# A change to a kernel

A Trainium2 kernel in Tile. Each change is traced through the code before it is run; then its result is given, and at the end why.

## The inputs

From the reference program:

~~~python
D_MODEL = 1024
BATCH = 1
SEQ = 256
DEPTH = 2
GRID_W = 64
CTX_LEN = 256
EPS = 1e-6
F32 = jnp.float32
D_MIX = D_MODEL
N_MIXERS = 4
D_GROUP = D_MIX // N_MIXERS
HY_ORDER = 2
HY_HEADS = 4
HY_SHORT = 3
HY_EMB = 33
HY_BANDS = (HY_EMB - 1) // 2
HY_FFN = 64
HY_TARGET = 1e-2
HY_FAST_PCT = 0.3
HY_SLOW_PCT = 1.5
GM_CHUNK = 128
GM_HEADS = 4
CV_WIDTH = 31
CV_GROUPS = 4
MLA_HEADS = 4
MLA_NOPE = 64
MLA_ROPE = 32
MLA_V = 64
MLA_Q_RANK = 192
MLA_KV_RANK = 128
ROPE_BASE = 10000.0
ATTN_BLOCK = 128
N_EXPERTS = 16
N_EXPERT_GROUPS = 4
EXPERTS_PER_GROUP = N_EXPERTS // N_EXPERT_GROUPS
TOP_K = 2
GROUP_SCORE_TOPK = 2
D_EXPERT = 512
HY_COLS = (HY_ORDER + 1) * D_GROUP
GM_COLS = 2 * D_GROUP
CV_COLS = 2 * D_GROUP
MQ_COLS = MLA_Q_RANK
MKV_COLS = MLA_KV_RANK + MLA_ROPE
HY_OFF = 0
GM_OFF = HY_OFF + HY_COLS
CV_OFF = GM_OFF + GM_COLS
MQ_OFF = CV_OFF + CV_COLS
MKV_OFF = MQ_OFF + MQ_COLS
IN_COLS = MKV_OFF + MKV_COLS
kernel_name = "hybrid_hymba_flow_block"
~~~

The reference program's inputs, by name, type and shape:

~~~text
x: float32 [1, 256, 1024]
c: float32 [1, 1024]
ctx: float32 [1, 256, 1024]
c_ctx: float32 [1024]
ada_w: float32 [2, 1024, 6144]
ada_b: float32 [2, 6144]
norm1_g: float32 [2, 1024]
norm2_g: float32 [2, 1024]
w_in: float32 [2, 1024, 2144]
hy_short_w: float32 [2, 3, 768]
hy_short_b: float32 [2, 768]
hy_f_w1: float32 [2, 33, 64]
hy_f_b1: float32 [2, 64]
hy_f_freq: float32 [2, 64]
hy_f_w2: float32 [2, 64, 64]
hy_f_b2: float32 [2, 64]
hy_f_w3: float32 [2, 64, 1024]
hy_bias: float32 [2, 2, 256]
gm_ln_g: float32 [2, 256]
gm_ln_b: float32 [2, 256]
gm_ws: float32 [2, 4, 128, 128]
gm_bs: float32 [2, 4, 128]
cv_dw_w: float32 [2, 31, 256]
cv_dw_b: float32 [2, 256]
cv_ln_g: float32 [2, 256]
cv_ln_b: float32 [2, 256]
mla_qa_norm: float32 [2, 192]
w_uq: float32 [2, 192, 384]
mla_kva_norm: float32 [2, 128]
w_ukv: float32 [2, 128, 512]
mix_norm_g: float32 [2, 1024]
w_out: float32 [2, 1024, 1024]
w_router: float32 [1024, 16]
router_bias: float32 [16]
exp_w_gate: float32 [2, 16, 1024, 512]
exp_w_up: float32 [2, 16, 1024, 512]
exp_w_down: float32 [2, 16, 512, 1024]
final_norm_g: float32 [1024]
~~~

## The kernel

This version passes the check below. Parts that the changes do not touch are left out, as marked.

~~~python
import math
from contextlib import ExitStack
import numpy as np
import concourse.bass as bass
import concourse.tile as tile
from concourse import mybir
from concourse._compat import with_exitstack
F32 = mybir.dt.float32
F32R = mybir.dt.float32r
I32 = mybir.dt.int32
AF = mybir.ActivationFunctionType
OP = mybir.AluOpType
AX = mybir.AxisListType
ET = mybir.EngineType
PSUM = bass.MemoryType.PSUM
DRAM = bass.MemoryType.DRAM
D = 1024
L = 256
NE = 16
EPS = 1e-6
CH = 2048
RING = 2
ARING = 3
WIDE, WIDER = (3, 4), (4, 0)
BANKS = {"tp": 1, "md": 1, "pj": 2, "sc": 2, "ob": 2}
ORDER = (0, 1, 6, 7, 4, 5, 2, 3)
MANUAL = {ET.PE}
SLOTS = (24, 24)
BLK = 64
QSCALE = 1.0 / math.sqrt(96.0)
TWO_PI_HI = 6.28125
TWO_PI_LO = 2.0 * math.pi - 6.28125
MAGIC = 12582912.0
PI_IN = 3.1415925
T_CONST, T_CONST2 = 9.0, 17.0
T_X = (14.3, 15.8, 22.0, 23.5)
T_ADA = (7.5, 13.0, 20.5, 26.0, 29.0, 32.0, 38.0, 41.0)
def _offsets(parts):
    at, out = 0, {}
    for name, n in parts:
        out[name] = (at, n)
        at += n
    return out, at
CONST, NCONST = _offsets([
# ... lines 45 to 48 left out
NFIRST, NLATE = CONST["df"][0], CONST["di"][0]
FCONST, NFCONST = _offsets([("kx0", 256), ("ki0", 256), ("dec", 512)])
PAR, NPAR = _offsets([
# ... lines 52 to 55 left out
FPAR, NFPAR = _offsets([("fq", 1), ("b1", 1), ("b2", 1), ("w1", 64), ("w2", 64), ("pad", 125), ("zt", 256),
                        ("w3", 1024)])
MISC, NMISC = _offsets([("ct", 256), ("n1g", 16), ("n2g", 16), ("adab", 192), ("wr", 256), ("rb", 16)])
PIECES = [["ckv", "mix", "cq0", "cva0", "cvb0", "hv0", "hx0", "hx1", "cva1", "cvb1", "hx2", "hx3", "gmu0",
# ... lines 60 to 62 left out
RANKS = [(7, 2, 2, 1, 3, 4, 2, 8), (4, 4, 2, 1, 2, 6, 4, 8)]
TURNS = [4 * (p % 4) + 3 - p // 4 for p in range(NE)]
class Loom:
    def __init__(self):
        self.t, self.tasks, self.events, self.spent = 0.0, [], {}, 0.0
    def add(self, gen, rank):
        self.tasks.append([rank, len(self.tasks), gen, self.t, None])
    def fire(self, name, delay=0.0):
        self.events[name] = self.t + self.spent + delay
# ... lines 72 to 100 left out
def hybrid_block_kernel(ctx: ExitStack, tc: tile.TileContext, xin, const, fconst, par, fpar, misc, fng,
                        ada, win, wout, exps, out, dump=None, upto=99):
    nc = tc.nc
    P = 128
    kc = ctx.enter_context(tc.tile_pool(name="kc", bufs=1))
    ring = ctx.enter_context(tc.tile_pool(name="ring", bufs=1))
    psp = ctx.enter_context(tc.tile_pool(name="psp", bufs=1, space=PSUM))
    drp = ctx.enter_context(tc.tile_pool(name="drp", bufs=1, space=DRAM))
    def right(name, bufs=1):
        return tc.tile_pool(name=name, bufs=bufs, side="right")
    def bank(tag="tp"):
        return psp.tile([P, 512], F32, name="b_" + tag, tag=tag, bufs=BANKS[tag])
    class Ring:
        def __init__(self, pool, size, tag=None):
            self.pool, self.size, self.tag, self.users = pool, size, tag, []
        def next(self, n):
            self.users.append(n)
            if self.tag is None:
                return self.pool[(len(self.users) - 1) % self.size]
            return self.pool.tile([P, CH], F32, name="w", tag=self.tag, bufs=self.size)
    class Stream:
        def __init__(self, *rings):
            self.rings = list(rings)
            self.plan, self.held = [], {}
            self.emitted = self.taken = 0
            self.released = {-1}
        def pump(self, most=1 << 30):
            while self.emitted < len(self.plan) and most:
# ... lines 129 to 141 left out
                self.emitted += 1
        def take(self, *spec):
            assert self.plan[self.taken] == spec, (self.plan[self.taken], spec)
            self.taken += 1
            return self.held.pop(self.taken - 1)
        def done(self, n=1, skip=0):
            held = [i for i in range(self.taken) if i not in self.released]
            self.released.update(held[skip:skip + n])
            self.pump()
    def source(kind, l, a):
        if kind == "ada":
            return ada[l * 24 + a]
        if kind == "win":
            return win[l, :, a * CH:min((a + 1) * CH, 17 * D)]
        if kind == "wout":
            return wout[l * 4 + a]
        return exps[l * NE * 6 + a]
    main = Stream(Ring(ring, RING, "w"))
# ... lines 160 to 167 left out
    def mm(out_, lhsT, rhs, **kw):
        n = 1
        for d in rhs.shape[1:]:
            n *= d
        cols = lhsT.shape[1]
        tiles = (4 if cols <= 32 else 2 if cols <= 64 else 1) if "tile_position" in kw else 1
        if lhsT.dtype == F32:
            loom.spent += max(n * 4 / 2400.0, 0.21) / tiles
        else:
            loom.spent += max(n / 2400.0, 0.06)
        nc.tensor.matmul(out_, lhsT=lhsT, rhs=rhs, **kw)
    def transpose(out_, in_, idn):
        loom.spent += 0.215
        nc.tensor.transpose(out_, in_, idn)
    def open_wide(name, size, mods_too=True):
        main.rings.append(Ring(ctx_wide.enter_context(tc.tile_pool(name=name, bufs=size)), size, "w"))
        if mods_too:
            main.rings.append(Ring(ring, ARING, "m"))
        main.pump()
    def close_wide():
        del main.rings[1:]
        ctx_wide.close()
    ctx_wide, late_ctx = ExitStack(), ExitStack()
    cst = kc.tile([P, NCONST], F32, name="cst")
    msc = kc.tile([P, NMISC], F32, name="msc")
    def C(name, a=0, b=None):
        at, n = CONST[name]
        return cst[:, at + a:at + (n if b is None else b)]
    def MS(name, a=0, b=None):
        at, n = MISC[name]
        return msc[:, at + a:at + (n if b is None else b)]
    ident = C("ident")
    ones = C("ones")
    mT = [kc.tile([P, 6, 8, 2], F32, name=f"mT{l}") for l in range(2)]
    half = kc.tile([P, 1], F32, name="half")
    nc.gpsimd.memset(half, -0.5)
    def inv_sqrt(pool, src, n, tag):
        r = pool.tile([P] + list(src.shape[1:]), F32, name=tag)
        nc.vector.tensor_scalar(r, src, 1.0 / n, EPS, op0=OP.mult, op1=OP.add)
        nc.gpsimd.tensor_tensor(r, r, half.to_broadcast(list(r.shape)) if len(r.shape) == 2 else
                                half[:, None, :].to_broadcast(list(r.shape)), op=OP.pow)
        return r
    rr = {"n": 0}
    def copy(dst, src):
        rr["n"] += 1
        if rr["n"] % 2:
            nc.scalar.activation(dst, src, AF.Copy)
        else:
            nc.vector.tensor_copy(dst, src)
    rowp = ctx.enter_context(tc.tile_pool(name="rowp", bufs=2))
    rp = ctx.enter_context(tc.tile_pool(name="rp", bufs=1))
    def mod_cols(l, a):
# ... lines 220 to 227 left out
        r = rowp.tile([P, L], F32, name="rows")
# ... lines 229 to 233 left out
        at = l * 96 + a * 4
        nc.vector.tensor_tensor(mT[l][:, v, 2 * i:2 * i + 2].rearrange("p q c -> p (q c)"), b[:, :4],
                                MS("adab", at, at + 4), op=OP.add)
    def mod_first():
        for a, t in zip(ada_first, T_ADA):
            yield ("at", t)
            yield from mod_cols(0, a)
            loom.fire(f"mod{a}", 0.5)
    def mod_rest():
        yield "h"
        for l, cols in ((0, ada_rest), (1, ada_first + ada_rest)):
            for a in cols:
                yield from mod_cols(l, a)
                yield 4.0
    def bcast(v, h, c):
        b = bank("ob")
        for q in range(4):
            nc.tensor.matmul(b[:, q * P:(q + 1) * P], lhsT=v[:, 4 * h + q, c:c + 1].to_broadcast([P, P]), rhs=ident,
                             start=True, stop=True)
        return b
    hbuf = drp.tile([512, D], F32, name="hbuf")
    ybuf = drp.tile([1024, D], F32, name="ybuf")
    kbuf = drp.tile([P, 5, 512], F32, name="kbuf")
    xres = {}
    fcs = {}
    def spectra(l, slot, KS):
        fs, w3 = fcs[f"fs{l}"], fcs[f"w3{l}"]
        def sine(src, b0):
            a = slot("sna")
            n = a[:64, L:]
            a = a[:64, :L]
            nc.vector.tensor_scalar(a, src, fs[:64, b0:b0 + 1], fs[:64, 0:1], op0=OP.add, op1=OP.mult)
            nc.vector.tensor_scalar(n, a, 1.0 / (2.0 * math.pi), MAGIC, op0=OP.mult, op1=OP.add)
            nc.vector.tensor_scalar(n, n, -MAGIC, None, op0=OP.add)
            nc.vector.scalar_tensor_tensor(a, n, -TWO_PI_HI, a, op0=OP.mult, op1=OP.add)
            nc.vector.scalar_tensor_tensor(a, n, -TWO_PI_LO, a, op0=OP.mult, op1=OP.add)
            nc.vector.tensor_scalar(a, a, PI_IN, -PI_IN, op0=OP.min, op1=OP.max)
            nc.scalar.activation(n, a, AF.Sin)
            return n
# ... lines 273 to 317 left out
        def spectrum(i, mat, src):
            b = bank("sc")
            for tt in range(2):
                mm(b, lhsT=mat(tt), rhs=src[tt].rearrange("p o c -> p (o c)"), start=(tt == 0), stop=(tt == 1))
            nc.vector.tensor_mul(KS[i], b, rn)
# ... lines 323 to 336 left out
    def mix(l):
        T = 4 if l == 0 else 2
        N = T * P
        S = N // L
        with ExitStack() as mctx:
# ... lines 342 to 348 left out
            def slot(name):
                return sl.tile([P, 512], F32, name=name, tag="sl")
            def seg(ap, w=L):
                return ap.rearrange("p (s t) -> p s t", t=w)
            pr = pp.tile([P, NPAR], F32, name="pr")
            def R(name, a=0, b=None):
                at, n = PAR[name]
                return pr[:, at + a:at + (n if b is None else b)]
            KS = [pp.tile([P, 512], F32, name=f"KS{i}") for i in range(5)]
            xs = []
            loom.events.clear()
            if l == 0:
                for t in range(4):
                    xres[t] = xp.tile([P, D], F32, name=f"x{t}")
                fs = [slot("fs") for _ in range(2)]
                w3 = [wp.tile([P, D], F32, name="w3", tag="wh") for _ in range(2)]
                fc = wp.tile([P, D], F32, name="fc", tag="wl")
# ... lines 366 to 390 left out
                def late_loads():
                    yield ("at", 33.0)
                    zero = slot("zero")
                    nc.gpsimd.memset(zero, 0.0)
                    nc.gpsimd.dma_start(ybuf.rearrange("(p r) (a d) -> p (r a) d", p=P, d=512),
                                        zero[:, None, :].to_broadcast([P, 16, 512]))
                    main.pump()
                    nc.sync.dma_start(pr, par[l])
                    nc.sync.dma_start(cst[:, NLATE:], const[:, NLATE:])
# ... lines 400 to 405 left out
            hh = hp.tile([P, 8, 512], F32R, name="hh", tag="hh")
            hl = hp.tile([P, 8, 512], F32R, name="hl", tag="hl")
            def rms(x):
                st = sm.tile([P, 2, 6], F32, name="st2")
                for h in range(2):
                    nc.vector.bn_stats(st[:, h], x[:, h * 512:(h + 1) * 512])
                mv = sm.tile([P, 2], F32, name="mv2")
                nc.vector.bn_aggr(mv, st)
                m = sm.tile([P, 1], F32, name="ms")
                nc.vector.scalar_tensor_tensor(m, mv[:, 0:1], mv[:, 0:1], mv[:, 1:2], op0=OP.mult, op1=OP.add)
                return inv_sqrt(sm, m, 1.0, "r1")
            def norm():
                ss = sm.tile([P, 4, 2], F32, name="ss", bufs=1)
                for t in range(4):
# ... lines 420 to 424 left out
                    else:
                        for h in range(2):
                            nc.scalar.activation(slot("junk"), src[h], AF.Square, accum_out=ss[:, t, h:h + 1])
                        s1 = sm.tile([P, 1], F32, name="s1")
# ... lines 429 to 439 left out
                aT = sm.tile([P, 8, 2], F32, name="aT", bufs=1)
# ... lines 441 to 476 left out
            def split(src, n=D):
                if l == 0:
                    wh = wp.tile([P, D], F32R, name="wh", tag="wh")
                    wl = wp.tile([P, D], F32R, name="wl", tag="wl")
                else:
                    ws = wp.tile([P, 2, D], F32R, name="ws", tag="ws")
                    wh, wl = ws[:, 0], ws[:, 1]
                nc.scalar.activation(wh[:, :n], src, AF.Copy)
                nc.gpsimd.tensor_tensor(wl[:, :n], src, wh[:, :n].bitcast(F32), op=OP.subtract)
                return wh, wl
            def mm3(dst, lhs, rhs, first, last, shared=False):
                for i, (a, b_) in enumerate(((0, 0), (1, 0), (0, 1))):
                    mm(dst, lhsT=lhs[a], rhs=rhs[b_], start=first and i == 0, stop=last and i == 2,
                       skip_group_check=shared)
# ... lines 491 to 509 left out
            def tok_bcast(r, g, width):
                b = bank()
                for t in range(width // P):
                    mm(b[:, t * P:(t + 1) * P], lhsT=r[:, g, t:t + 1].to_broadcast([P, P]), rhs=ident,
                       start=True, stop=True)
                return b
# ... lines 516 to 521 left out
            def into(t_, n):
                def f(b):
                    nc.scalar.activation(t_[:, :n], b[:, :n], AF.Copy)
                return f
            def short(i):
                def f(b):
                    zt = slot("zc")
                    z = seg(zt[:, :N])
                    p = seg(b[:, :N])
                    nc.scalar.activation(z, p, AF.Identity, bias=R("hsb", i, i + 1),
                                         scale=R("hsw", i * 3 + 1, i * 3 + 2))
                    nc.vector.scalar_tensor_tensor(z[:, :, 1:], p[:, :, :L - 1], R("hsw", i * 3, i * 3 + 1),
                                                   z[:, :, 1:], op0=OP.mult, op1=OP.add)
                    nc.vector.scalar_tensor_tensor(z[:, :, :L - 1], p[:, :, 1:], R("hsw", i * 3 + 2, i * 3 + 3),
                                                   z[:, :, :L - 1], op0=OP.mult, op1=OP.add)
                    zc[i] = zt
                return f
            def gate_a(i):
                def f(b):
                    gl = sm.tile([P, S, L + 30], F32, name="gl", bufs=2)
                    nc.gpsimd.memset(gl[:, :, 0:15], 0.0)
                    nc.gpsimd.memset(gl[:, :, L + 15:L + 30], 0.0)
                    nc.scalar.activation(gl[:, :, 15:L + 15], seg(b[:, :N]), AF.Copy)
                    gates[i] = gl
                return f
            def gate_b(i):
                def f(b):
                    sg = slot("sg")
                    nc.scalar.activation(sg[:, :N], b[:, :N], AF.Sigmoid)
                    gl = gates[i]
                    nc.gpsimd.tensor_tensor(gl[:, :, 15:L + 15], gl[:, :, 15:L + 15], seg(sg[:, :N]), op=OP.mult)
                    act_ = slot("cacc")
                    ac = seg(act_[:, :N])
                    nc.vector.tensor_scalar(ac, gl[:, :, 0:L], R("cvw", i * 31, i * 31 + 1), R("cvb", i, i + 1),
                                            op0=OP.mult, op1=OP.add)
                    cacc[i] = act_
                    gates[i] = ac, gl
                    loom.fire(f"gate{i}", 2.0)
                return f
            def taps(i):
                yield f"gate{i}"
                ac, gl = gates[i]
                for j in range(1, 31):
                    nc.vector.scalar_tensor_tensor(ac, gl[:, :, j:j + L], R("cvw", i * 31 + j, i * 31 + j + 1),
                                                   ac, op0=OP.mult, op1=OP.add)
                    if j % 2 == 0:
                        yield 2.0 if l == 0 else 1.2
                loom.fire(f"cvb{i}", 1.0)
            def gelu_u(i):
                def f(b):
                    g = slot("gu")
                    nc.scalar.activation(g[:, :N], b[:, :N], AF.Gelu_apprx_tanh)
                    gu[i] = g
                return f
# ... lines 576 to 623 left out
            def attention():
# ... lines 625 to 660 left out
                def qproj(m, n):
                    b = bank()
                    mm(b[:, :n], lhsT=R("uq", m * P, (m + 1) * P), rhs=cq0[:, :n], start=True, stop=False)
                    mm(b[:, :n], lhsT=R("uq", 512 + m * P, 512 + (m + 1) * P)[:64], rhs=mixs[:64, :n],
                       start=False, stop=True)
                    return b
# ... lines 667 to 683 left out
                def unit(s, h, qt):
# ... lines 685 to 693 left out
                    mx = sm.tile([P, 3], F32, name="mx", bufs=6)
# ... lines 695 to 738 left out
            def hyena():
# ... lines 740 to 742 left out
                for o in range(2):
# ... lines 744 to 754 left out
                    Y = {}
                    def KB(i):
                        return KS[i][:, o * L:(o + 1) * L][:, None, :].to_broadcast([P, S, L])
                    for m in range(2):
                        U = []
# ... lines 760 to 817 left out
            def conv_norm():
                yield "cv0"
                yield "cv1"
                yield from group(2, [cacc[0], cacc[1]])
            def spatial():
                yield "gv1"
                vn = []
                for m in range(T // 2):
                    v2 = slot("vn")
                    nc.scalar.activation(v2, vb[m], AF.Gelu_apprx_tanh)
                    for t in range(2):
                        v = v2[:, t * L:(t + 1) * L]
                        st = sm.tile([P, 6], F32, name="st")
                        nc.vector.bn_stats(st, v)
                        mv = sm.tile([P, 2], F32, name="mv")
# ... lines 833 to 855 left out
            def group(g, ys):
                r = yield from tok_inv([[(y, P, N) for y in ys]], L, "ry")
                b = tok_bcast(r, 0, N)
                for i in range(2):
                    if dump is not None:
                        dump(f"raw{l}_{g}_{i}", ys[i][:, :N])
                    y = slot("y32")
                    nc.vector.scalar_tensor_tensor(y[:, :N], ys[i][:, :N], R("mixg", 2 * g + i, 2 * g + i + 1), b[:, :N],
                                                   op0=OP.mult, op1=OP.mult)
                    ys32[2 * g + i] = y
                yield 1.5
# ... lines 867 to 886 left out
            if l == 0:
                yh = hp.tile([P, 8, 512], F32R, name="yh", tag="hh")
                yl = hp.tile([P, 8, 512], F32R, name="yl", tag="hl")
            else:
                y2 = hp.tile([P, 16, N], F32R, name="y2", tag="hh")
# ... lines 892 to 898 left out
            if l:
                hp2 = ctx_wide.enter_context(tc.tile_pool(name="hx", bufs=1))
                hx = [hp2.tile([P, T, D], F32R, name=n) for n in ("hxh", "hxl")]
                hx.append(hp2.tile([P, T, 4, BLK], F32R, name="ohf"))
                hf2 = hp.tile([P, 2, CH], F32, name="hf2", tag="hl")
                hf = hf2[:, 0].rearrange("p (t d) -> p t d", t=T)
            def spare():
                if l:
                    w2 = hp.tile([P, 2, CH], F32, name="w2", tag="hh")
                    main.rings += [Ring(wp, 2, "ws"), Ring([w2[:, 0], w2[:, 1]], 2)]
                    main.pump()
# ... lines 910 to 915 left out
    def four_onehots(dst, pd, g):
        for t in range(dst.shape[1]):
            nc.vector.tensor_tensor(dst[:, t], C("iota")[:, None, :BLK].to_broadcast([P, 4, BLK]),
                                    pd[:, t].rearrange("p (i r) -> p i r", r=4)[:, :, 3 - g:4 - g].to_broadcast([P, 4, BLK]),
                                    op=OP.is_equal)
    def four_fetch(dst, hx, oh, parts):
        T = oh.shape[1]
        for q in parts:
            b = bank("ob")
            for k in range(2):
                at = (2 * q + k) * P
                for i in range(2 * T):
                    nc.tensor.matmul(b[:, k * 256:(k + 1) * 256], lhsT=hx[i % 2][:, i // 2, at:at + P],
                                     rhs=oh[:, i // 2].rearrange("p i s -> p (i s)"), start=(i == 0), stop=(i == 2 * T - 1))
            copy(dst[q // 2][:, q % 2 * 2:q % 2 * 2 + 2].rearrange("p k i s -> p (k i s)"), b)
    def project(l, T, S, yh, yl, split, mm3, hx, hf, hp, spare):
        N = T * P
        V = nc.vector
        with ExitStack() as pctx:
            sb = pctx.enter_context(right(f"sb{l}"))
            ar = sb.tile([P, 8, 2], F32, name="ar")
# ... lines 937 to 940 left out
            wra = sb.tile([P, S, 8, 32], F32, name="wra")
            sw = sb.tile([P, S, 16], F32, name="sw")
# ... lines 943 to 949 left out
            a2, s2 = [[sb.tile([P, D], F32, name=f"{n}{c}") if l == 0 else xres[2 + i] for c in range(S)]
                      for i, n in enumerate(("a2", "s2"))]
            ssq = sb.tile([P, T, 4], F32, name="ssq")
            lg = bank("md")
            if hf is None:
                hf = sb.tile([P, T, D], F32, name="hf")
            def after(q, bs_, g1):
                qs = slice(q * L, (q + 1) * L)
                for t in range(T):
                    o = sb.tile([P, L], F32, name="o", bufs=2)
                    V.tensor_mul(o, bs_[t // 2][:, (t % 2) * L:(t % 2 + 1) * L], g1[:, t // 2])
                    (nc.gpsimd if t % 2 and q < 3 else V).tensor_tensor(xres[t][:, qs], xres[t][:, qs], o, op=OP.add)
                    nc.scalar.activation(sb.tile([P, L], F32, name="junk"), xres[t][:, qs], AF.Square,
# ... lines 963 to 965 left out
                for j in range(2):
# ... lines 967 to 970 left out
                    hk = sb.tile([P, N], F32, name="hk", tag="hk", bufs=2)
# ... lines 972 to 978 left out
            def rt(name, *shape, pool=sb):
                return pool.tile([P, 4] + list(shape), F32, name=name, tag=name)[:, :T]
            late = None
            for q in range(4):
                w = main.take("wout", l, q)
                bs_ = [bank(("pj", "sc")[q % 2]) for _ in range(T // 2)]
                g1 = sb.tile([P, S, L], F32, name="g1", bufs=2)
# ... lines 986 to 1018 left out
            lgs = sb.tile([P, N], F32, name="lgs", tag="hk", bufs=2)
# ... lines 1020 to 1062 left out
            M = rt("M", 16)
# ... lines 1064 to 1097 left out
            else:
                bf = bank("sc")
                for t in range(T):
                    q = sb.tile([P, BLK], F32, name="oh0", bufs=3)
                    V.tensor_scalar(q, C("iota2", 0, BLK), pd[:, t, TURNS[0]:TURNS[0] + 1], None, op0=OP.is_equal)
# ... lines 1103 to 1109 left out
            if l == 0:
                g = sb.tile([P, 512], F32, name="g0", tag="hk", bufs=2)
                nc.scalar.activation(g, bf, AF.Copy)
            b = bank()
            for t in range(T):
                for k in range(2):
                    q = sb.tile([P, P], F32, name="q1h", tag="q1h", bufs=4)
# ... lines 1117 to 1119 left out
            idx = rp.tile([P, 33], I32, name="idx", tag="idx")
# ... lines 1121 to 1123 left out
            gc = rp.tile([P, 2, 16], F32, name="gc", tag="gc")
# ... lines 1125 to 1127 left out
            if l == 0:
                h0 = rp.tile([P, 8, BLK], F32, name="h0", tag="h0")
# ... lines 1130 to 1138 left out
            cnt = rp.tile([P, 16], I32, name="cnt", tag="cnt")
            V.tensor_copy(cnt, b2[:, :16])
            if dump is not None:
                dump(f"sc{l}", sc.rearrange("p t e -> p (t e)"))
                dump(f"gw{l}", gw.rearrange("p t e -> p (t e)"))
                dump(f"M{l}", Mf)
        return dict(cnt=cnt, idx=idx, gc=gc, pd=pd, pk=pk, rk=rk, hx=hx, h0=h0)
    def to_index(dst, src, n, w, pool):
        e = pool.tile([P, w], F32, name="ixe")
        nc.vector.tensor_scalar(e[:n], src, 0.0, 1e6, op0=OP.is_equal, op1=OP.mult)
        nc.vector.scalar_tensor_tensor(dst, src, -1.0, e[:n], op0=OP.add, op1=OP.add)
    sT = kc.tile([P, 8, 32], F32, name="sT")
    xp = ctx.enter_context(tc.tile_pool(name="xp", bufs=1))
    def moe(l, cnt, idx, gc, pd, pk, rk, hx, h0):
        T = 4 if l == 0 else 2
        N = T * P
        S = N // L
        V = nc.vector
        with ExitStack() as mctx:
            ep = mctx.enter_context(right(f"ep{l}"))
            ew = mctx.enter_context(right(f"ew{l}", 2))
            if l == 0:
                G = [ep.tile([P, D], F32, name=f"G{i}") for i in range(2)]
                Y = [ep.tile([P, D], F32, name=f"Y{i}") for i in range(3)]
                HE = [ep.tile([P, 8, P], F32, name=f"HE{i}") for i in range(2)]
                for g in G + Y:
                    nc.gpsimd.memset(g, 0.0)
            def fill(g, ix):
                nc.gpsimd.indirect_dma_start(out=g, out_offset=None, in_=hbuf[:, :],
                                             in_offset=bass.IndirectOffsetOnAxis(ap=ix, axis=0),
                                             bounds_check=N - 1, oob_is_err=False)
            def count(e):
                return nc.values_load(cnt[0:1, e:e + 1], engines=[ET.Pool], min_val=0, max_val=N)
            def gather(p):
                e = TURNS[p]
                with tc.If(count(e) > BLK) as branch:
                    fill(G[p % 2], idx[:, e:e + 1])
                with branch.Else():
                    fill(G[p % 2][:BLK], idx[:BLK, e:e + 1])
            if l == 0:
                fill(G[1], idx[:, TURNS[1]:TURNS[1] + 1])
                with tc.If(count(TURNS[0]) > BLK):
                    fill(Y[2][BLK:], idx[:BLK, 32:33])
                gather(2)
            if WIDER[l]:
                open_wide(f"wider{l}", WIDER[l], False)
            if l == 0:
                g2 = [ep.tile([P, D], F32, name=f"g2{c}") for c in range(S)]
            else:
                g2f = ep.tile([P, 512], F32, name="g2f")
# ... lines 1189 to 1201 left out
            def onehot(e, cols, off=None):
                qs = []
                for t in range(T):
                    q = ew.tile([P, cols.shape[1]], F32R if l else F32, name=f"oh{t}", tag=f"oh{t}", bufs=1)
                    if off is None:
                        V.tensor_scalar(q, cols, pd[:, t, e:e + 1], None, op0=OP.is_equal)
                    else:
                        V.tensor_scalar(q, cols, off, pd[:, t, e:e + 1], op0=OP.add, op1=OP.is_equal)
                    qs.append(q)
                return qs
            def to_slots(h, b):
                copy(h.rearrange("p k s -> p (k s)"), b)
            def fetch(oh):
                h = rp.tile([P, 8, BLK], F32, name="hO", tag="h0")
                for j in range(4):
                    b = bank("ob")
                    for k in range(2):
                        at = (2 * j + k) * P
                        for i in range(2 * T):
                            nc.tensor.matmul(b[:, k * 256:(k + 1) * 256], lhsT=hx[i % 2][:, i // 2, at:at + P],
                                             rhs=oh[i // 2], start=(i == 0), stop=(i == 2 * T - 1))
                    copy(h[:, 2 * j:2 * j + 2], b.rearrange("p (k s) -> p k s", s=256)[:, :, :BLK])
                return h
            def turn(g, s0, n, tag="hE", part=None, h=None):
                if h is None:
                    h = ew.tile([P, 8, n], F32, name=tag, tag=tag, bufs=2 if tag == "hE" else 1)
# ... lines 1228 to 1237 left out
                return h
            def mm_in(w, h, s0=0, tag="pj"):
                b = bank(tag)
                for k in range(8):
                    for j in range(2):
                        at = (k % 2) * D + j * 512
                        x = h[k // 4][:, k % 4] if isinstance(h, list) else h[:, k, s0:s0 + BLK]
                        nc.tensor.matmul(b[64 * j:64 * j + 64], lhsT=x,
                                         rhs=w[k // 2][:, at:at + 512],
                                         start=(k == 0), stop=(k == 7), tile_position=(0, 64 * j))
                return b
            def act(b, gate, more=""):
                a = AM[bool(more) ^ turn_ % 2] if l else ew.tile([P, 512], F32, name="am", tag="am" + more, bufs=1)
                nc.scalar.activation(a[64:], b[:64], AF.Silu)
                V.scalar_tensor_tensor(a[64:], a[64:], gate[64:], b[64:], op0=OP.mult, op1=OP.mult)
                return a
            def spin(a, more="", aT=None):
                b = bank()
                for f in range(4):
                    nc.tensor.transpose(b[:, f * 64:(f + 1) * 64], a[64:, f * P:(f + 1) * P], ident[64:, 64:])
                if l:
                    aT = AT[turn_ % 2]
                elif aT is None:
                    aT = ew.tile([P, 4, 64], F32, name="aTe", tag="aTe" + more, bufs=1 if more else 2)
                copy(aT.rearrange("p f s -> p (f s)"), b[:, :256])
                return aT
            def mm_out(w, aT, b=None, between=None):
                b = bank("ob") if b is None else b
                for f in range(4):
                    if f == 2 and between:
                        between()
                    for j in range(2):
                        at = (f % 2) * D + j * 512
                        nc.tensor.matmul(b[64 * j:64 * j + 64], lhsT=aT[:, f, :], rhs=w[4 + f // 2][:, at:at + 512],
                                         start=(f == 0), stop=(f == 3), tile_position=(0, 64 * j))
                return b
            def rows(b, y):
                nc.scalar.activation(y[:, :512], b[:64], AF.Copy)
                V.tensor_copy(y[:, 512:], b[64:])
            def scatter(y, ix):
                nc.gpsimd.indirect_dma_start(out=ybuf[:2 * N, :],
                                             out_offset=bass.IndirectOffsetOnAxis(ap=ix, axis=0),
                                             in_=y, in_offset=None, bounds_check=2 * N - 1, oob_is_err=False)
            def spread(oh, tag="ohT"):
                b = bank("md")
                for t in range(T):
                    if l:
                        for j in range(2):
                            nc.tensor.matmul(b[64 * j:64 * j + 64, t * P:(t + 1) * P], lhsT=oh[t][:, :BLK].bitcast(F32),
                                             rhs=ident, start=True, stop=True, tile_position=(0, 64 * j))
                    else:
                        nc.tensor.transpose(b[:, t * P:(t + 1) * P], oh[t], ident)
                o = OT[((tag == "ohT1" and last) + turn_) % 3] if l else ew.tile([P, N], F32R, name=tag, tag=tag, bufs=1)
                nc.scalar.activation(o, b[:, :N], AF.Copy)
                return o
            def scale(oh, tag):
                b = bank("ob")
                for t in range(T):
                    for j in range(2):
                        nc.tensor.matmul(b[64 * j:64 * j + 64], lhsT=oh[t][:, :BLK],
                                         rhs=g2[t // 2][:, j * 512:(j + 1) * 512],
                                         start=(t == 0), stop=(t == T - 1), tile_position=(0, 64 * j))
                u = ew.tile([P, 512], F32, name="u", tag=tag, bufs=1)
                nc.scalar.activation(u, b, AF.Copy)
                return u
            def parts(b, tag="go", u=None):
                yf = u
                if l:
                    yf = ew.tile([P, 512], F32, name="yf", tag="yf", bufs=1)
                V.tensor_mul(yf, b, g2f if l else u)
                st = ST[((tag == "go" and last) + turn_) % 2] if l else ew.tile([P, D], F32R, name="st", tag=tag, bufs=1)
                for h in range(2):
                    a, o = slice(64 * h, 64 * h + 64), slice(64 - 64 * h, 128 - 64 * h)
                    cs = slice(h * 512, (h + 1) * 512)
                    nc.scalar.activation(st[a, cs], yf[a], AF.Copy)
                    V.tensor_tensor(st[o, cs], yf[a], st[a, cs].bitcast(F32), op=OP.subtract)
                return st
            def add(*blocks, only=None):
                for t in range(T) if only is None else only:
                    for h in range(2):
                        cs = slice(h * 512, (h + 1) * 512)
                        b = bank("ob")
                        for i, (st, ohT) in enumerate(blocks):
                            nc.tensor.matmul(b, lhsT=ohT[:, t * P:(t + 1) * P], rhs=st[:, cs],
                                             start=(i == 0), stop=(i == len(blocks) - 1))
                        V.tensor_tensor(xres[t][:, cs], b, xres[t][:, cs], op=OP.add)
            def block(e, w, h, gate, oh, ix, y):
                if local(e):
                    ohT = spread(oh, "ohT1")
                u = scale(oh, "u1") if l == 0 and local(e) else None
                b = mm_out(w, spin(act(mm_in(w, h, tag="md"), gate, "1"), "1"))
                if local(e):
                    add((parts(b, u=u), ohT))
                else:
                    rows(b, y[:BLK])
                    scatter(y[:BLK], ix)
            def overflow(e, w, cv, start, y):
                off = ew.tile([P, 1], F32, name="off", tag="off")
                V.memset(off, float(start))
                def another():
                    cols = C("iota2", 0, P * (1 + l))
                    b = bank()
                    for t in range(T):
                        for k in range(2):
                            q = ew.tile([P, P], F32, name="q1h", tag="q1h")
                            V.tensor_scalar(q, cols[:, :P], off, pk[:, t, k:k + 1], op0=OP.add, op1=OP.is_equal)
                            nc.tensor.matmul(b[:, :3], lhsT=q, rhs=rk[k][:, t, :, e],
                                             start=(t == 0 and k == 0), stop=(t == T - 1 and k == 1))
                    gate = ew.tile([P, 1], F32, name="gate", tag="gate")
                    V.tensor_copy(gate, b[:, 2:3])
                    oh = onehot(e, cols, off) if local(e) else None
                    ix = ew.tile([BLK, 2], I32, name="ixo", tag="ixo")
                    if l:
                        h = fetch(oh)
                    else:
                        to_index(ix, b[:BLK, :2], BLK, 2, ew)
                        nc.gpsimd.memset(y[BLK:], 0.0)
                        fill(y[BLK:], ix[:, 0:1])
                        h = turn(y, BLK, BLK, "hO")
                    block(e, w, h, gate, oh, ix[:, 1:2], y)
                    V.tensor_scalar(off, off, float(BLK), None, op0=OP.add)
                if l == 0:
                    with tc.For_i(start, cv, BLK):
                        another()
                else:
                    another()
                    with tc.If(cv > start + BLK):
                        another()
            if l == 0:
                last_h = HE[0].rearrange("p k s -> p (k s)")
                pairs = [(G[0], Y[0]), (G[1], last_h), (Y[2], Y[0]), (last_h, G[0])]
            def load(t):
                for k, y in enumerate(pairs[t]):
                    nc.sync.dma_start(y, ybuf[k * N + t * P:k * N + (t + 1) * P, :])
            def collect(t):
                y, z = pairs[t]
                nc.gpsimd.tensor_tensor(y, y, z, op=OP.add)
                V.tensor_mul(y, y, g2[t // 2])
                V.tensor_add(xres[t], xres[t], y)
                if t < 2:
                    load(t + 2)
            def local(e):
                return l or e == TURNS[-1]
            def third():
                p3 = ew.tile([P, 4, 2], F32, name="p3", tag="p3", bufs=1)[:, :T]
                V.tensor_scalar(p3, pk, float(-P), None, op0=OP.add)
                b = bank()
                for t in range(T):
                    for k in range(2):
                        q = ew.tile([P, P], F32, name="q1h", tag="q1h")
# ... lines 1388 to 1390 left out
                ix = ep.tile([BLK, 32], I32, name="ix3")
                to_index(ix, b[:BLK, :32], BLK, 32, ew)
                g = ep.tile([P, 16], F32, name="g3")
                V.tensor_copy(g[BLK:], b[:BLK, 32:48])
                return ix, g
            PE_ = {ET.PE}
            engs = [ET.PE, ET.DVE, ET.Activation] + ([] if l else [ET.Pool, ET.SP])
            h = h0
            w = aT = owed = None
            for p, e in enumerate(TURNS if l == 0 else []):
                last = p == NE - 1
                if 0 < p < NE - 2:
                    gather(p + 2)
                cv = nc.values_load(cnt[0:1, e:e + 1], engines=engs, min_val=0, max_val=N)
                pw, w = w, [main.take("exp", l, 6 * e + q) for q in range(6)]
                pT, aT = aT, ew.tile([P, 4, 64], F32, name="aTe", tag="aTe")
                prev = bank("sc") if p else None
                def leave():
                    y, ix = Y[(p - 1) % 3], idx[:, 16 + TURNS[p - 1]:17 + TURNS[p - 1]]
                    rows(prev, y[:BLK])
                    with tc.If(count(TURNS[p - 1]) > BLK) as branch:
                        scatter(y, ix)
                    with branch.Else():
                        scatter(y[:BLK], ix[:BLK])
                if last:
                    with tc.manual_schedule(engines=PE_):
                        mm_out(pw, pT, prev)
                    leave()
                    for t in range(2):
                        load(t)
                    oh = onehot(e, C("iota2", 0, P))
                    u = scale(oh, "u")
                Z = Y[(p + 1) % 3]
                if p == 2:
                    gates()
                with tc.manual_schedule(engines=PE_):
                    b0 = mm_in(w, h)
                    if p == 0:
                        ix3, g3 = third()
                    a0 = act(b0, gc[:, 0, e:e + 1])
                    if last:
                        ohT = spread(oh)
                def before(more=None):
                    got = []
                    def between():
                        spin(a0, aT=aT)
                        if more:
                            got.append(spin(more, "1"))
                    if not last:
                        for j in range(2):
                            turn(G[(p + 1) % 2], 0, P, part=j, h=HE[(p + 1) % 2])
                    if p and not last:
                        mm_out(pw, pT, prev, between)
                    else:
                        between()
                    return got
                with tc.If(count(e) > P):
                    fill(Z[BLK:], ix3[:, e:e + 1])
                with tc.If(cv > BLK) as branch:
                    with tc.manual_schedule(engines={ET.PE, ET.DVE} if last else PE_):
                        h, s0 = (h, BLK) if p else (turn(Y[2], BLK, BLK, "hO"), 0)
                        b1 = mm_in(w, h, s0, "md")
                        a1 = act(b1, gc[:, 1, e:e + 1], "1")
                        if last:
                            oh1 = onehot(e, C("iota2", P, 2 * P))
                            ohT1 = spread(oh1, "ohT1")
                        aT1, = before(a1)
                        if last:
                            u1 = scale(oh1, "u1")
                        if last:
                            first = mm_out(w, aT, bank("sc"))
                        b1 = mm_out(w, aT1)
                        if last:
                            for t in range(T):
                                collect(t)
                    if last:
                        add((parts(first, "st", u), ohT), (parts(b1, u=u1), ohT1))
                    else:
                        for j in range(2):
                            nc.scalar.activation(Y[p % 3][BLK:, j * 512:(j + 1) * 512], b1[64 * j:64 * j + 64], AF.Copy)
                    with tc.If(cv > P):
                        if last:
                            cols = ew.tile([P, P], F32, name="cols", tag="cols", bufs=1)
                            V.tensor_scalar(cols, C("iota2", 0, P), float(P), None, op0=OP.add)
                        block(e, w, turn(Z, BLK, BLK, "hO"), g3[:, e:e + 1], onehot(e, cols) if last else None,
                              ix3[:, 16 + e:17 + e], Z)
                        with tc.If(cv > P + BLK):
                            overflow(e, w, cv, P + BLK, Z)
                with branch.Else():
                    with tc.manual_schedule(engines=PE_):
                        before()
                        if last:
                            first = mm_out(w, aT, bank("sc"))
                    if last:
                        for t in range(T):
                            collect(t)
                        add((parts(first, "st", u), ohT))
                main.done(4 if p == 0 else 8 if last else 6)
                if p and not last:
                    leave()
                h = HE[(p + 1) % 2]
            if l:
                four = [[[hx[2][:, :4], hx[2][:, 4:]], hx[3]], [[xres[t].rearrange("p (k i s) -> p k i s", k=4, i=4) for t in (2, 3)],
                                 ep.tile([P, T, 4, BLK], F32R, name="ohs")]]
                off1 = ep.tile([P, 1], F32, name="off1")
                V.memset(off1, float(BLK))
                at = CONST["cosq"][0]
                AM = [cst[:, at + 512 * i:at + 512 * (i + 1)] for i in range(2)]
                AT = [rowp.tile([P, 4, 64], F32, name="rows") for _ in range(2)]
                OT = [ew.tile([P, N], F32R, name=f"ohT{i}", bufs=1) for i in range(3)]
                ST = [ew.tile([P, D], F32R, name=f"st{i}", bufs=1) for i in range(2)]
                def begin(p):
                    w = [main.take("exp", l, 6 * TURNS[p] + q) for q in range(6)]
                    return w, mm_in(w, [x[:, :, p % 4] for x in four[p // 4 % 2][0]])
                with tc.manual_schedule(engines=PE_):
                    w, b0 = begin(0)
            for p, e in enumerate(TURNS if l else []):
                last, turn_ = p == NE - 1, p
                cv = nc.values_load(cnt[0:1, e:e + 1], engines=engs, min_val=0, max_val=N)
                now, nxt = four[p // 4 % 2], four[(p // 4 + 1) % 2]
                pT = aT
                def rest(first=None):
                    with tc.If(cv > BLK) as branch:
                        oh1 = onehot(e, C("iota2"), off1)
                        ohT1 = spread(oh1, "ohT1")
                        b = mm_out(w, spin(act(mm_in(w, fetch(oh1)), gc[:, 1, e:e + 1], "1"), "1"))
                        if first is not None:
                            add((parts(first, "st"), was), (parts(b), ohT1))
                        else:
                            add((parts(b), ohT1))
                        with tc.If(cv > P):
                            overflow(e, w, cv, P, None)
                    if first is not None:
                        with branch.Else():
                            add((parts(first, "st"), was))
                with tc.manual_schedule(engines=PE_ if last else {ET.PE, ET.DVE, ET.Activation}):
                    if not last:
                        rest()
                        main.done(4, 2 if p else 0)
                    a0 = act(b0, gc[:, 0, e:e + 1])
                if p % 4 == 0 and p < NE - 4:
                    four_onehots(nxt[1], pd, p // 4 + 1)
                with tc.manual_schedule(engines=PE_):
                    if owed:
                        add(owed, only=[0])
                    if p:
                        prev = mm_out(pw, pT, bank("sc"))
                        main.done(2)
                        now_owed = parts(prev, "st"), before
                    if p < NE - 4:
                        four_fetch(nxt[0], hx, nxt[1], [p % 4])
                    aT = spin(a0)
                    was = spread([now[1][:, t, p % 4] for t in range(T)])
                    if owed:
                        add(owed, only=[1])
                    if p == 0:
                        gates()
                    owed = now_owed if p else None
                    if last:
                        add(owed)
                        first = mm_out(w, aT, bank("sc"))
                    else:
                        pw = w
                        w, b0 = begin(p + 1)
                before = was
                if last:
                    rest(first)
                    main.done(6)
            if dump is not None:
                for t in range(T):
                    dump(f"x{l}_{t}", xres[t])
# ... lines 1562 to 1575 left out
    with tc.tile_pool(name="fin", bufs=2) as fp:
        fg = fp.tile([P, D], F32, name="fg", bufs=1)
        nc.scalar.dma_start(fg, bass.AP(tensor=fng.tensor, offset=fng.offset, ap=[[0, P], [1, D]]))
        ss = fp.tile([P, 2], F32, name="ssf", bufs=1)
        for t in range(2):
            o = fp.tile([P, D], F32, name="of")
# ... lines 1582 to 1585 left out
def _constants():
    c = np.zeros((128, NCONST), np.float32)
    fc = np.zeros((128, NFCONST), np.float32)
    def put(name, a):
        a = np.asarray(a)
        dst, (at, n) = (c, CONST[name]) if name in CONST else (fc, FCONST[name])
        dst[:a.shape[0], at:at + n] = a.reshape(a.shape[0], -1)
    p = np.arange(128)
    put("ident", np.eye(128))
# ... lines 1595 to 1622 left out
    put("cosq", np.tile(cq, (4, 1)))
    put("sinq", np.tile(sq, (4, 1)))
# ... lines 1625 to 1636 left out
    put("iota", np.tile(np.arange(128), (128, 1)))
    put("iota2", np.tile(np.arange(128) % 64, (128, 2)) + 64 * (np.arange(256) >= 128))
# ... lines 1639 to 1642 left out
    put("wg", np.tile(4 - np.arange(4), (128, 1)))
    put("low", np.tile(np.tril(np.ones((4, 4)), -1).reshape(1, 16), (128, 1)))
    return c, fc, zt
def _pack(i):
# ... lines 1647 to 1652 left out
    for l in range(2):
        def put(name, v):
            at, n = PAR[name]
            par[l, :v.shape[0], at:at + n] = v.reshape(v.shape[0], -1)
        def cols(v):
            return v.reshape(-1, 128).T
        put("hsw", f["hy_short_w"][l].reshape(3, 6, 128).transpose(2, 1, 0))
# ... lines 1660 to 1665 left out
        at = PAR["qa"][0]
# ... lines 1667 to 1672 left out
        put("glg", np.tile(f["gm_ln_g"][l], (128, 1)))
        put("glb", np.tile(f["gm_ln_b"][l], (128, 1)))
# ... lines 1675 to 1678 left out
        at = PAR["uq"][0]
# ... lines 1680 to 1697 left out
    def putm(name, v):
        at, n = MISC[name]
        misc[:, at:at + n] = v.reshape(128, -1)
    putm("ct", ct)
    putm("wr", wr)
    putm("rb", np.tile(f["router_bias"], (128, 1)))
# ... lines 1704 to 1712 left out
    at = {"cq0": 1792, "cva0": 1280, "cva1": 1408, "cvb0": 1536, "cvb1": 1664, "hv0": 512, "hv1": 640,
          "hx0": 0, "hx1": 128, "hx2": 256, "hx3": 384, "gmu0": 768, "gmu1": 896, "ckv": 1984}
# ... lines 1715 to 1724 left out
    for n, at in (("exp_w_gate", 0), ("exp_w_up", 512)):
# ... lines 1726 to 1730 left out
_INS = ["xin", "const", "fconst", "par", "fpar", "misc", "fng", "ada", "win", "wout", "exps"]
def kernel(**inputs):
# ... lines 1733 to 1739 left out
    for name in _INS:
        v = packed[name]
        arrays[f"in_{name}_dram"] = v
        args.append(nc.dram_tensor(f"in_{name}_dram", v.shape, _mybir.dt.from_np(v.dtype), kind="ExternalInput").ap())
    args.append(nc.dram_tensor("out_0_dram", (1, L, D), F32, kind="ExternalOutput").ap())
# ... lines 1745 to 1749 left out
~~~

## The check

Each version is built for the chip and then run in the instruction-level simulator with its race detector on. The run must end, and the outputs must be finite and agree with the reference within bounds. A version can fail by a data race, a semaphore race, a deadlock, NaN or inf, wrong values, a read of memory that it has not written, or a refusal by the build. The simulator fills memory that was never written with NaN and refuses most reads of bytes that still belong to an earlier tile. Tile gives a tile its slot at its first write; tiles of one tag take their slots in the order in which the code first writes them, while other ready work may be reordered; a deadlock over slots is found when the kernel is built.

## Change 1, to the kernel above

~~~diff
--- before.py
+++ after.py
@@ -1199,10 +1199,10 @@
                                          lhsT=mT[l][:, 5, 4 * h + q, 0:1].to_broadcast([P, 64]), rhs=ident,
                                          start=True, stop=True, tile_position=(0, 64 * h))
                 V.tensor_copy(g2f, b)
-            def onehot(e, cols, off=None):
+            def onehot(e, cols, off=None, name="oh"):
                 qs = []
                 for t in range(T):
-                    q = ew.tile([P, cols.shape[1]], F32R if l else F32, name=f"oh{t}", tag=f"oh{t}", bufs=1)
+                    q = ew.tile([P, cols.shape[1]], F32R if l else F32, name=f"{name}{t}", bufs=1)
                     if off is None:
                         V.tensor_scalar(q, cols, pd[:, t, e:e + 1], None, op0=OP.is_equal)
                     else:
@@ -1394,7 +1394,7 @@
                 V.tensor_copy(g[BLK:], b[:BLK, 32:48])
                 return ix, g
             PE_ = {ET.PE}
-            engs = [ET.PE, ET.DVE, ET.Activation] + ([] if l else [ET.Pool, ET.SP])
+            engs = [ET.PE, ET.DVE, ET.Activation, ET.Pool, ET.SP]
             h = h0
             w = aT = owed = None
             for p, e in enumerate(TURNS if l == 0 else []):
@@ -1499,21 +1499,18 @@
                 AT = [rowp.tile([P, 4, 64], F32, name="rows") for _ in range(2)]
                 OT = [ew.tile([P, N], F32R, name=f"ohT{i}", bufs=1) for i in range(3)]
                 ST = [ew.tile([P, D], F32R, name=f"st{i}", bufs=1) for i in range(2)]
-                def begin(p):
-                    w = [main.take("exp", l, 6 * TURNS[p] + q) for q in range(6)]
-                    return w, mm_in(w, [x[:, :, p % 4] for x in four[p // 4 % 2][0]])
-                with tc.manual_schedule(engines=PE_):
-                    w, b0 = begin(0)
+                oh1 = onehot(TURNS[0], C("iota2"), off1, "on")
             for p, e in enumerate(TURNS if l else []):
                 last, turn_ = p == NE - 1, p
                 cv = nc.values_load(cnt[0:1, e:e + 1], engines=engs, min_val=0, max_val=N)
                 now, nxt = four[p // 4 % 2], four[(p // 4 + 1) % 2]
-                pT = aT
+                pw, pT, w = w, aT, [main.take("exp", l, 6 * e + q) for q in range(6)]
                 def rest(first=None):
                     with tc.If(cv > BLK) as branch:
-                        oh1 = onehot(e, C("iota2"), off1)
-                        ohT1 = spread(oh1, "ohT1")
-                        b = mm_out(w, spin(act(mm_in(w, fetch(oh1)), gc[:, 1, e:e + 1], "1"), "1"))
+                        with tc.manual_schedule(engines=PE_):
+                            a1 = act(mm_in(w, fetch(oh1)), gc[:, 1, e:e + 1], "1")
+                            ohT1 = spread(oh1, "ohT1")
+                            b = mm_out(w, spin(a1, "1"))
                         if first is not None:
                             add((parts(first, "st"), was), (parts(b), ohT1))
                         else:
@@ -1523,14 +1520,17 @@
                     if first is not None:
                         with branch.Else():
                             add((parts(first, "st"), was))
-                with tc.manual_schedule(engines=PE_ if last else {ET.PE, ET.DVE, ET.Activation}):
-                    if not last:
-                        rest()
-                        main.done(4, 2 if p else 0)
-                    a0 = act(b0, gc[:, 0, e:e + 1])
+                if not last:
+                    rest()
                 if p % 4 == 0 and p < NE - 4:
                     four_onehots(nxt[1], pd, p // 4 + 1)
                 with tc.manual_schedule(engines=PE_):
+                    b0 = mm_in(w, [x[:, :, p % 4] for x in now[0]])
+                    if not last:
+                        main.done(4, 2 if p else 0)
+                    a0 = act(b0, gc[:, 0, e:e + 1])
+                    if not last:
+                        oh1 = onehot(TURNS[p + 1], C("iota2"), off1, "on")
                     if owed:
                         add(owed, only=[0])
                     if p:
@@ -1549,9 +1549,6 @@
                     if last:
                         add(owed)
                         first = mm_out(w, aT, bank("sc"))
-                    else:
-                        pw = w
-                        w, b0 = begin(p + 1)
                 before = was
                 if last:
                     rest(first)
~~~

### Trace

1. The hunks in order.
- `onehot` gains `name="oh"` and loses `tag=`; this touches the `ew` tags `oh0..oh3` and adds `on0`, `on1`, each with `bufs=1`.
- `engs` includes Pool and SP in layer 1 too; this touches the registers of `cv`.
- `begin` is removed. `oh1 = onehot(TURNS[0], C("iota2"), off1, "on")` is made before the loop.
- `main.take` of six chunks moves to the top of turn p, with `pw` taking the old `w`.
- In `rest`, `onehot` leaves the `If`. `act` comes before `spread`, inside a PE manual schedule; banks ob, pj, md, tp and `AM`, `AT`, `OT` are touched.
- The outer manual schedule around `rest` goes. `four_onehots` precedes `b0 = mm_in(...)`, and `main.done(4, ...)`, `act` and the next `onehot` join the PE block.
- The `else` with `begin(p + 1)` is removed.

2. Does dropping `tag=` change slot sharing? The default tag follows the tile's name, so the name `oh{t}` gives the tag `oh{t}` as before. Layer 0 and `overflow` call `onehot` without `name`. Those paths are unchanged.

3. Which `oh1` does `rest` see? `rest` no longer assigns it, so it reads the variable of `moe` at call time.
- Turn 0: `rest()` reads the one-hot of `TURNS[0]` = 3, made before the loop. The PE block then makes that of `TURNS[1]` = 7.
- Turn 5: `rest()` reads the tile made in turn 4 for `TURNS[5]` = 6, and `e` = 6.
- Turn 14 makes `TURNS[15]` = 12. Turn 15 makes none, and `rest(first)` at its end reads expert 12.
The expert matches on every trip. `off1` is written by `V.memset(off1, float(BLK))` before the first `onehot`, and `pd` comes from `project`.

4. Can the single slot of `on0`/`on1` lock up? Tile p is written outside any branch and read by `fetch` and `spread` inside the `If` of turn p. Tile p+1 is written in the PE block of turn p, after `rest()` in the code. The `If` is scheduled as one unit and needs nothing that tile p+1 produces. A skipped branch leaves tile p written and unread, which is harmless. In `overflow`, `oh = onehot(e, cols, off)` uses the tags `oh0`, `oh1`, so it does not claim the `on` slot from inside the branch. Before the loop the DVE write needs a free slot, `pd`, `off1` and `C("iota2")`, so no cycle appears there either.

5. Space. `C("iota2")` has 256 columns, so each `on` tile is 256 × 4 = 1024 bytes per partition, and T = 2 in layer 1. The `oh` tags remain for `overflow`, so pool `ew1` grows by 2048 bytes per partition. Layer 0 does not grow. The total cannot be formed: `sm`, `sl`, `wp`, `hp` and the ring sizes in layer 1 are partly left out. The kernel reuses `cst` for `AM`, `rowp` for `AT` and `xres[2]`, `xres[3]` for `four`, which suggests a tight layer 1. A refusal for space is therefore possible, but the printed lines do not show it.

6. Order of `take` and `done`. `pump` is partly left out. Old order: take 6 (expert 3), `done(4, 0)`, take 6 (expert 7), `done(4, 2)`, `done(2)`, take 6. New order: take 6 at the top of turn 0, `done(4, 0)`, take at the top of turn 1, `done(4, 2)`, `done(2)`, take. No `done` stood between the old `begin(p + 1)` and the next turn's top, so each `take` follows the same `done` calls and `held.pop` finds its chunk.
- Turn 1: held are chunks 4, 5 and 6..11. `done(4, 2)` releases 6..9, and `done(2)` releases 4, 5 after `mm_out(pw, pT, ...)`.
- Turn 15: held are two old chunks and six new ones. `done(2)` and `done(6)` release all.

7. Are chunks released before their last reader is traced? This matters for the untagged ring `[w2[:, 0], w2[:, 1]]`, where a refill overwrites the same tile. `main.done(4, ...)` now comes after both `rest()` and `b0 = mm_in(w, ...)`, the readers of `w[0..3]`. Chunks 4, 5 are read by `mm_out(w, ...)` in `rest` of turn p and as `pw` in turn p+1, before `done(2)`. The refill DMAs are traced after those reads, so Tile records a write-after-read wait. The DMAs wait on matmuls that are earlier in PE order.

8. `four` buffers. `four_onehots(nxt[1], ...)` at p = 0 writes `ohs`, and `mm_in` reads `now[0]`, which is `hx[2]`. `four_fetch(nxt[0], ..., [p % 4])` fills parts 0..3 over turns 0..3, so turn 4 finds all of `xres[2]`, `xres[3]` written. At p = 4, `nxt[1]` is `hx[3]`, last read by `spread` in turn 3. `nxt[0]` is `hx[2]`, last read by `mm_in` in turn 3. `rest` reads `hx[0]`, `hx[1]` only. The later `mm_in` meets the same data as before.

9. `AM`, `AT`, `OT`, `ST`.
- `a1` uses `AM[1 ^ p % 2]` and `a0` uses `AM[p % 2]`. `a1` is consumed by `spin` in the branch before `overflow` rewrites that buffer.
- `spin(a1, "1")` writes `AT[p % 2]`, while `pT` is `AT[(p - 1) % 2]`.
- `spread(oh1, "ohT1")` writes `OT[p % 3]`. At p = 5 that is `OT[2]`, while `before` is `OT[1]` and `owed` holds `OT[0]`. At the last turn it writes `OT[1]`, while `was` is `OT[0]`.
- `parts(b)` writes `ST[p % 2]`, and `owed` holds `ST[(p - 1) % 2]`.
The indices are unchanged, and none collides.

10. PSUM with PE order fixed in the branch. `fetch` takes four ob banks over two slots, and each is freed by a `copy` on ACT or DVE. `mm_in` takes pj and is read by `act`. `spread` takes md, `spin` takes tp, and `mm_out` takes ob, held until `parts(b)`. `add` rotates ob tiles, and its second tile waits on `parts`, which is traced earlier. At the last turn `first` holds one sc slot of two. `b0` no longer crosses the branch, so pj pressure falls. Every PE instruction waits only on producers traced before it. `spread` writes column tiles `(0, 0)` and `(0, 64)`; the Trainium skill, "PSUM — Partial Sum Buffer", allows column tiles one bank on disjoint partitions and warns only of different row tiles.

11. Waits lost with the removed blocks. The outer schedule fixed the order on PE, DVE and ACT around `rest`, `done` and `act`. It carried no data wait of its own, since Tile derives semaphores from tile accesses. The new DVE `onehot` sits between `act` and `add(owed)` and shares no bytes with them. Loading `cv` on Pool and SP makes five engines, the set that layer 0 loads; it reads `cnt[0:1, e:e + 1]`, written in `project` and in range.

12. Weighing. No certain fault was found. The possible ones rank as a refusal for the extra 2048 bytes in `ew1`, then a slot deadlock at build from the new order. The riskiest new access is the read of `on0`/`on1` inside the `If`, followed by reuse of the slot. It is closed by `oh1 = onehot(TURNS[p + 1], ...)` standing after `rest()` and being skipped on the last turn. The forecast is a pass.

Verdict before the run: it passes the check (chance of passing: 69 in 100).

### Result

The version passed the check.

## Why change 1 passed

A near version deadlocked:

~~~text
DeadlockException: Deadlock detected!
Tile oh0_11629 (needed by I-11611, BassTileConditionalBlock from kernel.py::1518) is waiting for a slot of tag 'oh0' (without tag= or offset=, a tile's tag is its name) of pool 'ew1' (bufs=1); all of that tag's slots are held by oh0_11490.
If the tiles on a line above must be live at the same time, raise bufs= for their tag or give some of them another tag.
  line 1742, in kernel: with _tile.TileContext(nc) as tc:
~~~

From that version to this one:

~~~diff
--- before.py
+++ after.py
@@ -1200,8 +1200,8 @@
                                          start=True, stop=True, tile_position=(0, 64 * h))
                 V.tensor_copy(g2f, b)
-            def onehot(e, cols, off=None):
+            def onehot(e, cols, off=None, name="oh"):
                 qs = []
                 for t in range(T):
-                    q = ew.tile([P, cols.shape[1]], F32R if l else F32, name=f"oh{t}", tag=f"oh{t}", bufs=1)
+                    q = ew.tile([P, cols.shape[1]], F32R if l else F32, name=f"{name}{t}", bufs=1)
                     if off is None:
                         V.tensor_scalar(q, cols, pd[:, t, e:e + 1], None, op0=OP.is_equal)
@@ -1500,5 +1500,5 @@
                 OT = [ew.tile([P, N], F32R, name=f"ohT{i}", bufs=1) for i in range(3)]
                 ST = [ew.tile([P, D], F32R, name=f"st{i}", bufs=1) for i in range(2)]
-                oh1 = onehot(TURNS[0], C("iota2"), off1)
+                oh1 = onehot(TURNS[0], C("iota2"), off1, "on")
             for p, e in enumerate(TURNS if l else []):
                 last, turn_ = p == NE - 1, p
@@ -1531,5 +1531,5 @@
                     a0 = act(b0, gc[:, 0, e:e + 1])
                     if not last:
-                        oh1 = onehot(TURNS[p + 1], C("iota2"), off1)
+                        oh1 = onehot(TURNS[p + 1], C("iota2"), off1, "on")
                     if owed:
                         add(owed, only=[0])
~~~

The weak spot is the hoisted one-hot. `oh1` is now written outside `with tc.If(cv > BLK)` and read inside it by `fetch(oh1)` and `spread(oh1, "ohT1")`. The same block holds `overflow`, whose `oh = onehot(e, cols, off)` allocates one-hot tiles of its own with `bufs=1`.

Two rules decide the case. The message states that without `tag=` a tile's tag is its name. It also shows that the conditional block as a whole needs the slot. A tile allocated inside a block, nested ones included, therefore cannot share a one-slot tag with a tile that is written before that block and read inside it.

The near version left both under `oh0`. `oh0_11629`, needed by block `I-11611`, waits for the only slot, held by `oh0_11490`. Counted from the hunk headers, line 1518 is the nested `with tc.If(cv > P):` around `overflow`, so the waiting tile is that of `overflow`. The holder is the hoisted `oh1`, the tile of tag `oh0` written last before that block. Its readers stand before the nested block, but it was written outside the enclosing `with tc.If(cv > BLK)` and still holds the slot inside it. The build found the deadlock, so no program was produced.

Here `name=f"{name}{t}"` without `tag=`, with `"on"` at both hoisted calls, puts `oh1` in `on0` and `on1` and leaves `oh0` and `oh1` to `overflow`. The cost is 2 × 1024 = 2048 bytes per partition in `ew1`. In the kernel before the change both calls used `oh{t}`. That was safe because `oh1` was made inside the branch and last read before `overflow`. Renaming at only one of the two calls: not run.

On a chip. No chip run of this version is shown, and a pass in the simulator leaves that open.

The trace in hindsight. Step 4 decided it: `overflow` uses the tags `oh0`, `oh1` and so does not claim the `on` slot inside the branch. Step 12 instead credited the place of `onehot` after `rest()`; the near version has that place too and deadlocked.

One statement in step 9 is false: "`parts(b)` writes `ST[p % 2]`". On the last turn the index is (1 + 15) % 2, so it writes `ST[0]`, while `parts(first, "st")` writes `ST[1]`. The second half of that sentence also fails on the last turn: when `rest(first)` runs, `owed` holds `ST[1]`, not `ST[(p - 1) % 2]`, and `add(owed)` has already read it. Nothing collides.

Steps 5, 6 and 7 rested on left-out pool sizes and `pump`, and step 8 on how `hx[2]` and `hx[3]` are set. The result settles both open doubts: the 2048 bytes fit and the build found no slot deadlock.

To carry over. When a tile's write is hoisted out of a `tc.If` while its readers stay inside, list every tile allocated in that block, nested branches and helpers included, and check that none shares the hoisted tile's tag beyond what `bufs` allows.
